# A change to a kernel

A Trainium2 kernel in raw Bass for eight cores. Each change is traced through the code before it is run; then its result is given, and at the end why.

## The inputs

From the reference program:

~~~python
D_MODEL = 1024
BATCH = 4
SEQ = 4096
DEPTH = 1
CHUNK = 64
N_META = 16
Q_BLOCK = 128
D_CONV = 512
CONV_WIDTH = 31
N_HEADS = 8
QK_NOPE = 64
QK_ROPE = 32
V_HEAD = 64
D_ATTN = N_HEADS * V_HEAD
Q_LORA = 384
KV_LORA = 256
ROPE_THETA = 10000.0
D_MIX = D_CONV + D_ATTN
D_IN = 2 * D_CONV + Q_LORA + KV_LORA + QK_ROPE
D_FF = 2816
FFN_CONV_WIDTH = 3
EPS = 1e-6
NEG = -1e30
def setup_inputs(seed: int = 0) -> dict:
    key = jax.random.key(seed)
    ks = jax.random.split(key, 24)
    f32 = jnp.float32
    def nrm(k, shape, scale):
        return jax.random.normal(k, shape, f32) * scale
    def gain(k, shape):
        return 1.0 + 0.02 * jax.random.normal(k, shape, f32)
    L = DEPTH
    return {
        'x': jax.random.normal(ks[0], (BATCH, SEQ, D_MODEL), f32),
        'meta_tokens': nrm(ks[1], (N_META, D_MODEL), 1.0),
        'mix_norm_g': gain(ks[2], (L, D_MODEL)),
        'w_in': nrm(ks[3], (L, D_MODEL, D_IN), D_MODEL ** -0.5),
        'q_norm_g': gain(ks[4], (L, Q_LORA)),
        'w_uq': nrm(ks[5], (L, Q_LORA, N_HEADS * (QK_NOPE + QK_ROPE)), Q_LORA ** -0.5),
        'kv_norm_g': gain(ks[6], (L, KV_LORA)),
        'w_ukv': nrm(ks[7], (L, KV_LORA, N_HEADS * (QK_NOPE + V_HEAD)), KV_LORA ** -0.5),
        'conv_w': nrm(ks[8], (L, CONV_WIDTH, D_CONV), CONV_WIDTH ** -0.5),
        'conv_b': nrm(ks[9], (L, D_CONV), 0.02),
        'conv_ln_g': gain(ks[10], (L, D_CONV)),
        'conv_ln_b': nrm(ks[11], (L, D_CONV), 0.02),
        'conv_out_g': gain(ks[12], (L, D_CONV)),
        'attn_out_g': gain(ks[13], (L, D_ATTN)),
        'w_out': nrm(ks[14], (L, D_MIX, D_MODEL), D_MIX ** -0.5),
        'ffn_norm_g': gain(ks[15], (L, D_MODEL)),
        'w_ffn_up': nrm(ks[16], (L, D_MODEL, 2 * D_FF), D_MODEL ** -0.5),
        'ffn_conv_w': nrm(ks[17], (L, FFN_CONV_WIDTH, 2 * D_FF), FFN_CONV_WIDTH ** -0.5),
        'ffn_conv_b': nrm(ks[18], (L, 2 * D_FF), 0.02),
        'w_ffn_down': nrm(ks[19], (L, D_FF, D_MODEL), D_FF ** -0.5),
        'final_norm_g': gain(ks[20], (D_MODEL,)),
    }
~~~

## The kernel

This version passes the check below. Parts that the changes do not touch are left out, as marked.

~~~python
import numpy as np
import ml_dtypes
from contextlib import ExitStack
import concourse.bass as bass
import concourse.mybir as mybir
from concourse.bass_utils import run_bass_kernel_spmd
F32 = mybir.dt.float32
BF = mybir.dt.bfloat16
AF = mybir.ActivationFunctionType
ALU = mybir.AluOpType
D = 1024
SEG = 512
SEGW = SEG + 2
NQ = 4 * SEGW
HALO = 32
NOWN = 2048
NPRE = 2048
NMETA = 16
NK = NPRE + NMETA + NOWN
KOWN = NPRE + NMETA
EPS = 1e-6
SCALE = 96 ** -0.5
NEGM = -30000.0
V_GOUT = 0
V_CB = 8
V_LG = V_CB + 16
V_LB = V_LG + 16
V_FW = V_LB + 16
V_FB = V_FW + 132
NV = V_FB + 44
class Arena:
    def __init__(self, nc, lo=16512, hi=229344):
        self.nc = nc
        self.lo = lo
        self.hi = hi
        self.n = 0
    def _size(self, shape, dt):
        n = 1
        for x in shape[1:]:
            n *= x
        b = n * (2 if dt == BF else 4)
        return (b + 31) // 32 * 32
    def up(self, name, shape, dt=F32):
        sz = self._size(shape, dt)
        off = self.lo
        self.lo += sz
        assert self.lo <= self.hi, ("SBUF overflow", name, self.lo, self.hi)
        self.n += 1
        return self.nc.alloc_sbuf_tensor_at("%s_%d" % (name, self.n), list(shape), dt, offset=off)
    def down(self, name, shape, dt=F32):
        sz = self._size(shape, dt)
        self.hi -= sz
        assert self.lo <= self.hi, ("SBUF overflow", name, self.lo, self.hi)
        self.n += 1
        return self.nc.alloc_sbuf_tensor_at("%s_%d" % (name, self.n), list(shape), dt, offset=self.hi)
def blocks_of(n, bs=128):
    return [(r, min(bs, n - r)) for r in range(0, n, bs)]
def build():
    nc = bass.Bass("TRN2", target_bir_lowering=False)
    es = ExitStack()
    def dram(name, shape, dt=F32, out=False):
        return nc.dram_tensor(name, list(shape), dt, kind="ExternalOutput" if out else "ExternalInput")
# ... lines 63 to 88 left out
    h1_d = nc.dram_tensor("h1_spill", [NOWN, D], F32, kind="Internal")
    A = Arena(nc)
# ... lines 91 to 94 left out
    phase_mean = cpat[:, 36:164]
    vecs = A.up("vecs", [128, NV])
# ... lines 97 to 108 left out
    ps = es.enter_context(nc.psum_tensor("ps", [128, 8, 512], F32))
# ... lines 110 to 120 left out
    R = A.up("R", [128, 16, 4, 136], BF)
    mark_R = A.lo
    T = A.up("T", [128, 16, 36, 32], BF)
# ... lines 124 to 131 left out
    uTh = A.up("uTh", [128, 4, 128], BF)
# ... lines 133 to 141 left out
    A.lo = mark_swT
    uT = A.up("uT", [128, 4, 4, 4, 128], BF)
    A.lo = mark_wuq
    xts += [A.up("xt%d" % (3 + i), [128, D]) for i in range(2)]
    NX = len(xts)
    A.lo = mark_R
# ... lines 148 to 159 left out
    wstage = [A.up("wst%d" % i, [128, 512]) for i in range(2)]
    A.lo, A.hi = mark1, top_hi
    y1 = A.up("y1", [128, 16, 128])
    ybf = A.up("ybf", [128, 16, 132], BF)
    ysq = A.up("ysq", [128, 16, 132], BF)
    cstat = A.up("cstat", [128, 3, 132])
    A.lo = mark1 + 24288
    y0 = A.up("y0", [128, 16, 132])
    y2 = A.up("y2", [128, 16, 128])
    ys = [y0, y1, y2, y0]
    A.lo = mark1 + 24288
    swsq = A.up("swsq", [128, 16, 132], BF)
    A.lo = mark_persist
    A.hi = top_hi
# ... lines 174 to 179 left out
    A.lo = top_hi - 4 * 4096
    gffn = A.up("gffn", [128, D])
    xt5 = [A.up("xt5_%d" % i, [128, D]) for i in range(3)]
    A.lo = mark_act + 4 * 4096
# ... lines 184 to 188 left out
    A.lo = mark_swT
    accs = [[A.up("acc%d_%d" % (i, z), [128, SEG]) for z in range(2)] for i in range(3)]
    sgs = [A.up("sg%d" % i, [128, SEG]) for i in range(2)]
    A.lo = nT2_lo = mark_persist + 4096
# ... lines 193 to 197 left out
    def sem(name):
        return es.enter_context(nc.semaphore(name))
# ... lines 200 to 222 left out
    def units_of(b):
        return [n for n in (kv_at.get(b), q_at.get(b)) if n is not None]
# ... lines 225 to 227 left out
    GL = []
# ... lines 229 to 232 left out
    def on_dve(b):
        return b < 17 and b % 2 == 1
    def n_dve(b):
        return sum(on_dve(x) for x in range(b))
    def n_act(b):
        return b - n_dve(b)
# ... lines 239 to 253 left out
    s_relh = sem("halo_phases_placed")
# ... lines 255 to 273 left out
    s_glu = sem("glu_done")
    END1 = [(s_nT, n_act(NB1)), (s_nTb, n_dve(NB1)), (s_latT, NU1), (s_lat, NU1), (s_glu, 20), (s_pltr, NU1), (s_pglu, 20), (s_nb, NB1)]
    CU = [(s, v) for s in range(3) for v in range(4)] + [(3, -1)] + [(3, v) for v in range(4)]
    STAT_AFTER = {5: 0, 9: 1, 13: 2}
    NORM_AFTER = {7: 0, 11: 1, 14: 2}
    s_pcv = sem("conv_product")
    s_y = sem("conv_biased")
    s_ybf = sem("conv_bf16")
    s_ysq = sem("conv_squared")
    s_pstat = sem("ln_sums")
    s_mean = sem("ln_mean_copied")
    s_m2a = sem("ln_mean_squared")
    s_var = sem("ln_var_steps")
    s_sq2 = sem("ln_root")
    s_rs = sem("ln_rstd")
    s_t1 = sem("ln_centred")
    s_t2 = sem("ln_scaled")
    s_hz = sem("ln_halo_steps")
# ... lines 292 to 295 left out
    s_rsT = sem("swish_rstd_placed")
    def last_conv_unit(s):
        return max(x for x, cu in enumerate(CU) if cu[0] == s)
    def tok_cols(tile, halo, kc, k, r):
        return halo[:, kc, :] if k < 0 else tile[:, kc, k * SEG + r:k * SEG + r + 128]
    s_ropeq = sem("ropeq_loaded")
# ... lines 302 to 307 left out
    v_cols = [kb * 128 for kb in range(16)] + [NPRE] + [KOWN + kb * 128 for kb in range(16)]
    def key_unit(pr, c0, eng):
        return ("K", pr, c0, NMETA if c0 == NPRE else SEG, eng)
    def value_unit(pr, i):
        return ("V", pr, v_sets[i], NMETA if i == 4 else 128, "dve")
    def query_unit(h, k):
        return ("Q", h, k, 8 if k < 0 else SEG, "dve")
    def attention_units(h):
        us = []
        hb = [(kb * 128, 128, kb) for kb in range(16)] + [(NPRE, NMETA, 16)] + [(KOWN + kb * 128, 128, 17 + kb) for kb in range(12)]
        for k in range(4):
            banks = []
            for j in range(k):
                banks += [[(j * 512 + r, 128, 96, j * 4 + r // 128, 0)] for r in range(0, 512, 128)]
                banks += [[(KOWN + j * 512 + r, 128, 96, 17 + j * 4 + r // 128, 0)] for r in range(0, 512, 128)]
            banks += [[(k * 512 + r, 128, 97, k * 4 + r // 128, 0)] for r in range(0, 512, 128)]
            dia = [(KOWN + k * 512 + 128 * d, 128, 105, 17 + k * 4 + d, 128 * d) for d in range(4)]
            banks += [[dia[0]], [dia[1], dia[3]], [(NPRE, NMETA, 96, 16, 0)], [dia[2]]]
            ng = len(banks) // 2
            for gi in range(ng):
                grp = []
                for bk in range(2):
                    c0 = 0
                    for (kc0, nk, K, bi, qo) in banks[2 * gi + bk]:
                        grp.append((kc0, nk, K, bi, qo, bk * 512 + c0))
                        c0 += SEG - qo
                us.append(("G", h, k, grp, gi == 0, gi == ng - 1))
            us.append(("E", h, k))
        us.append(("H", h, -1, hb, True, True))
        us.append(("E", h, -1))
        return us
    def evictions(un):
        return 1 if un[0] in ("V", "S") or (un[0] == "Q" and un[2] < 0) else 2 if un[0] == "K" else 3
    def spread(us, extra):
        out, done, g, spent = [], 0, 0, 0
        ng = sum(x[0] == "G" for x in us)
        total = sum(evictions(x) for x in extra)
        for x in us:
            out.append(x)
            if x[0] == "G":
                g += 1
                while done < len(extra) and spent * ng < total * g:
                    out.append(extra[done])
                    spent += evictions(extra[done])
                    done += 1
        return out + extra[done:]
    def slot_units(h, k):
        return [x for x in attention_units(h) if x[2] == k]
    def slot_supply(pr, h, k, eng):
        return [key_unit(pr, k * SEG, eng), query_unit(h, k), key_unit(pr, KOWN + k * SEG, eng), value_unit(pr, k), value_unit(pr, 5 + k)]
    U3 = slot_supply(0, 0, 0, "act") + [key_unit(0, NPRE, "act"), value_unit(0, 4)]
    for k in range(3):
        U3 += spread(slot_units(0, k), slot_supply(0, 0, k + 1, "act"))
    U3 += spread(slot_units(0, 3), [query_unit(0, -1)] + [query_unit(1, k) for k in (0, 1, 2, 3, -1)])
    U3 += slot_units(0, -1)
    for h in range(1, 8):
# ... lines 364 to 371 left out
        mixed = []
        for i in range(max(len(supply), len(more))):
            mixed += supply[i:i + 1] + more[2 * i:2 * i + 2]
        mixed += more[2 * max(len(supply), len(more)):]
        if h == 1:
            mixed = [y for i, x in enumerate(mixed) for y in ([("S", i // 4 - 1, None, None, "dve"), x] if i in (4, 8, 12, 16) else [x])]
        U3 += spread(attention_units(h), mixed)
    gidx, eidx, slot, nprod_at = {}, {}, {}, {}
    slot_user = []
# ... lines 381 to 409 left out
    NG, NE = len(gidx), len(eidx)
    bank7_before = {u: bank7[i - 1] for i, u in enumerate(bank7) if i >= 1}
    def needed(un):
        _, h, k, grp, first, last = un
        tiles = {(m[0] // SEG * SEG if m[0] < NPRE else NPRE if m[0] == NPRE else KOWN + (m[0] - KOWN) // SEG * SEG) for m in grp}
        us = [supply_of[("K", h // 2, c0)] for c0 in tiles] + [supply_of[("Q", h, k)]]
        return (max([act_at[x] for x in us if x in act_at], default=0), max([kv_at3[x] for x in us if x in kv_at3], default=0),
                max(q_at3[x] for x in us if x in q_at3))
    def needed_values(un):
        return max(kv_at3[supply_of[("V", un[1] // 2, m[2] if un[0] == "H" else m[3])]] for m in un[3])
# ... lines 420 to 434 left out
    NSP = [5, 6, 5]
    NPROD = len(nprod_at)
    DOWN_BANK = [4, 0, 2, 6]
    def up_bank(m):
        return 2 * ((m + 1) % 3)
    UPU = [(j, k) for j in range(22) for k in range(4)]
# ... lines 441 to 476 left out
    def sp_program(e):
# ... lines 478 to 480 left out
        for b, (src, row, nb, r0, g, kcol, wcol, ck, cq) in enumerate(B1):
# ... lines 482 to 488 left out
            if b == 3:
                e.dma_start(cpat[:], cpat_d.ap()).then_inc(s_cpat, 16)
                e.dma_start(vecs[:], vecs_d.ap()).then_inc(s_vecs, 16)
            if b == 5:
                e.dma_start(gq[:], gq_d.ap()).then_inc(s_gq, 16)
            if b == 29:
                e.wait_ge(s_glu, 4)
                for f in range(4):
                    for gm in range(4):
                        for i in range(4):
                            e.dma_start(R[f * 32:f * 32 + 32, 4 * i + gm, :, 0:8],
                                        uTh[gm * 32:gm * 32 + 32, i, f * 32:f * 32 + 32].rearrange("c (s n) -> c s n", s=4)).then_inc(s_relh, 16)
        for s in range(4):
            e.wait_ge(s_glu, 8 + 4 * s)
            for f in range(4):
                for gm in range(4):
                    e.dma_start(R[f * 32:f * 32 + 32, gm:16:4, s, 8:136], uT[gm * 32:gm * 32 + 32, :, s, f, :]).then_inc(s_rel[s], 16)
        for (s, v) in END1:
            e.wait_ge(s, v)
        for i in range(4):
            e.dma_start(KTs[i][64:96, :], krotT[:, :]).then_inc(s_msk, 16)
            e.dma_start(KTs[i][96:113, :], maskk_d.ap()).then_inc(s_msk, 16)
            e.dma_start(QTs[i][96:113, :, :].rearrange("p k c -> p (k c)"), maskq_d.ap()).then_inc(s_msk, 16)
# ... lines 512 to 522 left out
        for c in range(2):
            for g in range(16):
                e.dma_start(swH[g % 4 * 32:g % 4 * 32 + 32, g // 4, c:8:2], swHp[64 + 32 * c:96 + 32 * c, g, :], allow_slow_non_contiguous=True).then_inc(s_swT, 16)
        e.wait_ge(s_swr, 1)
        for f in range(4):
            for r in range(4):
                e.dma_start(statc[f * 32:f * 32 + 32, 2, 1 + r:17:4], rs_out[r * 32:r * 32 + 32, f:16:4], allow_slow_non_contiguous=True).then_inc(s_rsT, 16)
        for c in range(2):
            e.dma_start(statc[c:8:2, 2, 0:1], rs_out[0:4, 16 + c:17 + c]).then_inc(s_rsT, 16)
        for n in range(16):
            if n >= 2:
                e.wait_ge(s_wout, n - 1)
            kc, hf = n // 2, n % 2
            e.dma_start(wstage[n % 2][:], wout_d.ap()[:, kc, hf * 512:(hf + 1) * 512]).then_inc(s_wst[n % 2], 16)
        e.wait_ge(s_prod, NPROD)
        e.dma_start(gfin[:], gfin_d.ap()).then_inc(s_gains5, 16)
# ... lines 539 to 572 left out
    def pool_program(e):
# ... lines 574 to 577 left out
        for t in range(STEPS1):
            b = t - 6
            if 0 <= b < NB1:
                nb = B1[b][2]
                for n in units_of(b):
                    e.wait_ge(s_usq, n + 1)
                    e.tensor_scalar(statu[:nb, 3 * n + 1:3 * n + 2], statu[:nb, 3 * n:3 * n + 1], EPS, None, ALU.add).then_inc(s_ume, 1)
                    e.wait_ge(s_ume, n + 1)
                    e.tensor_tensor(statu[:nb, 3 * n + 2:3 * n + 3], statu[:nb, 3 * n + 1:3 * n + 2], mhalf[:nb, 0:1], ALU.pow).then_inc(s_urc, 1)
            b = t - 1
            if 0 <= b < NB1:
                nb = B1[b][2]
                e.wait_ge(s_xsq, b + 1)
                e.tensor_scalar(stat1[:nb, 3 * b + 1:3 * b + 2], stat1[:nb, 3 * b:3 * b + 1], EPS, None, ALU.add).then_inc(s_xme, 1)
                e.wait_ge(s_xme, b + 1)
                e.tensor_tensor(stat1[:nb, 3 * b + 2:3 * b + 3], stat1[:nb, 3 * b + 1:3 * b + 2], mhalf[:nb, 0:1], ALU.pow).then_inc(s_xrc, 1)
# ... lines 594 to 603 left out
        for (s, v) in END1:
            e.wait_ge(s, v)
        for x, (s, v) in enumerate(CU):
            if s >= 1 and x != 13:
                e.wait_ge(s_pstat, s)
            e.wait_ge(s_y, x + 1)
            if v < 0:
                e.tensor_copy(ybf[:, :, 128:132], ys[s][:, :, 128:132]).then_inc(s_ybf, 1)
            else:
                e.tensor_copy(ybf[:, 4 * v:4 * v + 4, 0:128], ys[s][:, 4 * v:4 * v + 4, 0:128]).then_inc(s_ybf, 1)
        e.wait_ge(s_pcv, 17)
        for i in range(2):
            e.memset(Vts[i][:, :, :, 64:65], 1.0).then_inc(s_mem3, 1)
        nw = 0
        for u in sorted(list(q_at3) + [s_at[s] - 10.5 for s in s_at] + [s_at[3] + 2.5]):
            if u == s_at[3] + 2.5:
                e.wait_ge(s_kvd, kv_at3[s_at[3]])
                e.tensor_tensor(rs_out[:, 0:16], rs_in[:, 0:16], mhalf[:, 0:1].broadcast_to([128, 16]), ALU.pow)
                e.tensor_tensor(rs_out[0:4, 16:18], rs_in[0:4, 16:18], mhalf[0:4, 0:1].broadcast_to([4, 2]), ALU.pow).then_inc(s_swr, 1)
                e.wait_ge(s_swr, 1)
                continue
# ... lines 625 to 639 left out
            QT = QTs[h % 4]
# ... lines 641 to 760 left out
                    mm = e.transpose(psb[:, b % 2, kc * 128:kc * 128 + nb], nbs[b % 2][:nb, kc * 128:(kc + 1) * 128], ident[:nb, :nb])
                mm.then_inc(s_ptr, 1)
    def pe_stats(e, s):
        w = 132 if s == 3 else 128
        e.wait_ge(s_ybf, last_conv_unit(s) + 1)
        e.wait_ge(s_ysq, last_conv_unit(s) + 1)
        if s >= 1:
            e.wait_ge(s_m2a, s)
            e.wait_ge(s_var, 2 * s)
        for g in range(16):
            e.matmul(ps[:, 5, 0:w], phase_mean, ybf[:, g, 0:w], start=(g == 0), stop=(g == 15), skip_group_check=True)
        for g in range(16):
            mm = e.matmul(ps[:, 5, 256:256 + w], phase_mean, ysq[:, g, 0:w], start=False, stop=(g == 15), skip_group_check=True)
        mm.then_inc(s_pstat, 1)
    def pe_stage2(e):
        e.wait_ge(s_nT, n_act(NB1))
        e.wait_ge(s_nTb, n_dve(NB1))
        e.wait_ge(s_latT, NU1)
        e.wait_ge(s_lat, NU1)
        e.wait_ge(s_relh, 16 * 64)
        for x, (s, v) in enumerate(CU):
            if v == 0:
                e.wait_ge(s_rel[s], 16 * 16)
            if s == 0:
                e.wait_ge(s_T, 4 * v + 4)
            if x >= 5:
                e.wait_ge(s_y, x - 4)
            if v < 0:
                for g in range(16):
                    for m in range(1, 9):
                        mm = e.matmul(ps[:, x % 5, g * 4:g * 4 + 4], T[:, g, 4 * m:4 * m + 4, :].rearrange("p a b -> p (a b)"), R[:, g, :, m - 1],
                                      start=(g == 0 and m == 1), stop=(m == 8), skip_group_check=True)
            else:
                for gi in range(4):
                    g = 4 * v + gi
                    for m in range(9):
                        mm = e.matmul(ps[:, x % 5, gi * 128:gi * 128 + 128], T[:, g, 4 * m:4 * m + 4, :].rearrange("p a b -> p (a b)"), R[:, g, s, m:m + 128],
                                      start=(gi == 0 and m == 0), stop=(m == 8), skip_group_check=True)
            mm.then_inc(s_pcv, 1)
            if x in STAT_AFTER:
                if x == 5:
                    e.wait_ge(s_cpat, 16)
                    e.wait_ge(s_plat, NU1)
                pe_stats(e, STAT_AFTER[x])
    def pe_attention(e):
        e.wait_ge(s_w3, 16 * 7)
        e.wait_ge(s_y, 17)
        e.wait_ge(s_glu, 20)
        have = [0, 0, 0, 0]
        for t in range(len(U3) + 4):
            u = t
            if u in nprod_at:
                un = U3[u]
                if u in slot:
                    r = slot[u]
                    bank = 2 * (r % 3)
                    if r >= 3:
                        v = slot_user[r - 3]
                        if v in gidx:
                            e.wait_ge(s_exp, gidx[v] + 1)
                        else:
                            e.wait_ge(s_pact, act_at[v])
# ... lines 823 to 857 left out
            elif u in gidx:
                r = slot[u]
                b0 = 2 * (r % 3)
                if gidx[u] == 0:
                    pe_stats(e, 3)
                if r % 3 == 2 and r < 6:
                    e.wait_ge(s_m2a, 4)
                    e.wait_ge(s_var, 8)
                if r >= 3:
                    v = slot_user[r - 3]
                    if v in gidx:
                        e.wait_ge(s_exp, gidx[v] + 1)
                    else:
                        e.wait_ge(s_pact, act_at[v])
                kind, h, k, grp, first, last = U3[u]
                KT, QT = KTs[h % 4], QTs[h % 4]
# ... lines 874 to 897 left out
            if u in gidx:
# ... lines 899 to 902 left out
                e.wait_ge(s_exp, g + 1)
                if g == 0:
                    e.wait_ge(s_mem3, 2)
                nv = needed_values(U3[u])
                if nv > have[3]:
                    e.wait_ge(s_kvd, nv)
                    have[3] = nv
# ... lines 910 to 960 left out
    def pe_up(e):
        for m in range(3, 88):
            pe_up_unit(e, m)
# ... lines 964 to 1002 left out
    def pe_program(e):
        pe_stage1(e)
        pe_stage2(e)
        pe_attention(e)
        pe_mix(e)
        pe_up(e)
        pe_down(e)
    def act_stage1(e):
        glu_at = {gl[4] + 1: m for m, gl in enumerate(GL)}
        for t in range(STEPS1):
            b = t - 8
            if 0 <= b < NB1:
                nb, kcol, wcol = B1[b][2], B1[b][5], B1[b][6]
                for n in units_of(b):
# ... lines 1017 to 1022 left out
                    else:
# ... lines 1024 to 1026 left out
                        else:
                            src = psb[:, tb, 0:384].rearrange("p (k t) -> p k t", k=3)
                            e.activation(cqnT[:, :, wcol:wcol + nb], src, AF.Copy).then_inc(s_latT, 1)
            if t in glu_at:
                m = glu_at[t]
                ntok = GL[m][3]
                e.wait_ge(s_pglu, m + 1)
                if m >= 2:
                    e.wait_ge(s_glu, m - 1)
                e.activation(sig_sb[m % 2][:, 0:ntok], ps[:, 7, 0:ntok], AF.Sigmoid).then_inc(s_sig, 1)
            b = t - 6
            if 0 <= b < NB1:
                nb = B1[b][2]
                for n in units_of(b):
                    w = 256 if U1[n][1] == "kv" else 384
                    e.wait_ge(s_plat, n + 1)
                    if n >= 1:
                        e.wait_ge(s_usq, n)
                    e.activation(junku[:nb, 0:w], ps[:nb, 4 + n % 2, 0:w], AF.Square, scale=w ** -0.5, accum_out=statu[:nb, 3 * n + 0:3 * n + 1]).then_inc(s_usq, 1)
            b = t - 4
            if 0 <= b < NB1 and not on_dve(b):
# ... lines 1048 to 1053 left out
                src = psb[:, b % 2, :].rearrange("p (k t) -> p k t", k=8)[:, :, 0:nb]
                e.activation(nTs[g % 3][:, :, r0:r0 + nb], src, AF.Copy).then_inc(s_nT, 1)
            b = t - 1
            if 0 <= b < NB1:
                nb = B1[b][2]
                e.wait_ge(s_x[b % NX], 16 * (b // NX + 1))
                if b >= 1:
                    e.wait_ge(s_xsq, b)
                e.activation(junk[:nb], xts[b % NX][:nb], AF.Square, scale=D ** -0.5, accum_out=stat1[:nb, 3 * b + 0:3 * b + 1]).then_inc(s_xsq, 1)
    def act_square_unit(e, x):
        s, v = CU[x]
        if s >= 1 and x != 13:
            e.wait_ge(s_pstat, s)
        e.wait_ge(s_y, x + 1)
        if v < 0:
            e.activation(ysq[:, :, 128:132], ys[s][:, :, 128:132], AF.Square).then_inc(s_ysq, 1)
        else:
            e.activation(ysq[:, 4 * v:4 * v + 4, 0:128], ys[s][:, 4 * v:4 * v + 4, 0:128], AF.Square).then_inc(s_ysq, 1)
    def act_root(e, s):
        w = 132 if s == 3 else 128
        e.wait_ge(s_var, 2 * s + 2)
        e.activation(cstat[:, 1, 0:w], cstat[:, 1, 0:w], AF.Sqrt).then_inc(s_sq2, 1)
    def act_moments(e, s):
        w = 132 if s == 3 else 128
        e.wait_ge(s_pstat, s + 1)
        if s >= 1:
            e.wait_ge(s_t1, 2 * s)
            e.wait_ge(s_rs, s)
        e.activation(cstat[:, 0, 0:w], ps[:, 5, 0:w], AF.Copy).then_inc(s_mean, 1)
        e.activation(cstat[:, 1, 0:w], ps[:, 5, 0:w], AF.Square).then_inc(s_m2a, 1)
    def act_swish(e, s):
        for g in range(16):
            if g % 8 == 0:
                e.wait_ge(s_t2, 2 * s + g // 8 + 1)
            e.activation(R[:, g, s, 8:136], ys[s][:, g, 0:128], AF.Silu, bias=vecs[:, V_LB + g:V_LB + g + 1],
                         scale=vecs[:, V_LG + g:V_LG + g + 1]).then_inc(s_sw, 1)
        if s == 3:
            e.wait_ge(s_hz, 2)
            e.activation(swHp[:], ys[s][:, :, 128:132], AF.Silu).then_inc(s_swh, 1)
    def act_stage2(e):
        for (s, v) in END1:
            e.wait_ge(s, v)
        e.wait_ge(s_vecs, 16)
        for x in range(6):
            act_square_unit(e, x)
        act_moments(e, 0)
        act_square_unit(e, 6)
        act_root(e, 0)
        act_square_unit(e, 7)
        act_swish(e, 0)
        act_square_unit(e, 8)
        act_square_unit(e, 9)
        act_moments(e, 1)
        act_square_unit(e, 10)
        act_root(e, 1)
        act_square_unit(e, 11)
        act_swish(e, 1)
        act_square_unit(e, 12)
        act_square_unit(e, 13)
        act_moments(e, 2)
        act_square_unit(e, 14)
        act_root(e, 2)
        act_square_unit(e, 15)
        act_square_unit(e, 16)
    def act_attention(e):
        for u, un in enumerate(U3):
            if u in gidx and gidx[u] == 0:
                act_moments(e, 3)
                act_root(e, 3)
            if u in gidx and gidx[u] == 4:
                act_swish(e, 2)
                act_swish(e, 3)
            if u in act_at:
                _, pr, c0, n, eng = un
                e.wait_ge(s_prod, nprod_at[u])
                for i in range(2):
                    ev = e.activation(KTs[2 * pr % 4 + i][0:64, c0:c0 + n], ps[64 * i:64 * i + 64, 2 * (slot[u] % 3), 0:n], AF.Copy)
                ev.then_inc(s_pact, 1)
                continue
            if un[0] not in ("G", "H"):
                continue
            kind, h, k, grp, first, last = un
            g = gidx[u]
            b0 = 2 * (slot[u] % 3)
            e.wait_ge(s_qk, g + 1)
            if kind == "H":
                if h >= 1:
                    e.wait_ge(s_pv, pv_halo[h - 1])
                e.activation(PTh[:].rearrange("p b c -> p (b c)")[:, 0:232], ps[:, b0, 0:232], AF.Exp, scale=SCALE).then_inc(s_exp, 1)
            else:
                w = grp[-1][5] + SEG - grp[-1][4]
                nk = max(m[1] for m in grp)
                if g >= 3:
                    e.wait_ge(s_pv, g - 2)
                e.activation(PTs[g % 3][:nk, 0:w], ps[:nk, b0:b0 + 2, :].rearrange("p b c -> p (b c)")[:, 0:w], AF.Exp, scale=SCALE).then_inc(s_exp, 1)
    def act_mix(e):
        for (s, v) in END3:
            e.wait_ge(s, v)
        for t in range(NF1 + 4):
            n = t
            if n < NF1:
                nb = F1B[n][2]
                src = ohal[:, :] if n == 0 else otok[:, n - 1, :]
                if n >= 1:
                    e.wait_ge(s_osq, n)
                e.activation(junko[:nb], src, AF.Square, scale=512 ** -0.5, accum_out=statc[:nb, 0, 17 + n:18 + n]).then_inc(s_osq, 1)
                e.wait_ge(s_osq, n + 1)
                e.activation(statc[:nb, 1, 17 + n:18 + n], statc[:nb, 0, 17 + n:18 + n], AF.Identity, bias=EPS).then_inc(s_oms, 1)
# ... lines 1162 to 1222 left out
    def act_program(e):
        act_stage1(e)
        act_stage2(e)
        act_attention(e)
        act_mix(e)
        act_up(e)
        act_down(e)
    def dve_stage1(e):
        e.wait_ge(s_ident, 16)
        glu_at = {gl[4] + 1: m for m, gl in enumerate(GL)}
        for t in range(STEPS1):
# ... lines 1234 to 1244 left out
            if 0 <= b < NB1:
                nb, ck, cq = B1[b][2], B1[b][7], B1[b][8]
                for n in units_of(b):
# ... lines 1248 to 1252 left out
                    if kind == "kv":
# ... lines 1254 to 1266 left out
                        e.wait_ge(s_rope, 6 * k + 5)
                        e.tensor_tensor(kr[:nb, 16:32], rtmp[:nb, 2, :], rtmp[:nb, 3, :], ALU.add).then_inc(s_rope, 1)
                        e.scalar_tensor_tensor(latkv[k % 2][:nb, 0:256], ps[:nb, bank, 0:256], statu[:nb, 3 * n + 2:3 * n + 3], gkv[:nb], ALU.mult, ALU.mult).then_inc(s_lat, 1)
                    else:
# ... lines 1271 to 1297 left out
            if 6 <= t < 22:
                e.tensor_tensor(T[:, t - 6, :, :], chan_eye.unsqueeze(1).broadcast_to([128, 36, 32]),
                                wtab[:, t - 6, :].unsqueeze(2).broadcast_to([128, 36, 32]), ALU.mult).then_inc(s_T, 1)
    def dve_variance(e, s):
        w = 132 if s == 3 else 128
        e.wait_ge(s_m2a, s + 1)
        e.tensor_tensor(cstat[:, 1, 0:w], ps[:, 5, 256:256 + w], cstat[:, 1, 0:w], ALU.subtract).then_inc(s_var, 1)
        e.wait_ge(s_var, 2 * s + 1)
        e.tensor_scalar(cstat[:, 1, 0:w], cstat[:, 1, 0:w], EPS, None, ALU.add).then_inc(s_var, 1)
    def dve_norm(e, s):
        w = 132 if s == 3 else 128
        e.wait_ge(s_sq2, s + 1)
        e.wait_ge(s_mean, s + 1)
        e.reciprocal(cstat[:, 2, 0:w], cstat[:, 1, 0:w]).then_inc(s_rs, 1)
        for hf in range(2):
            y = ys[s][:, 8 * hf:8 * hf + 8, 0:w]
            e.tensor_tensor(y, y, cstat[:, 0, 0:w].unsqueeze(1).broadcast_to([128, 8, w]), ALU.subtract).then_inc(s_t1, 1)
        e.wait_ge(s_rs, s + 1)
        e.wait_ge(s_t1, 2 * s + 2)
        for hf in range(2):
            y = ys[s][:, 8 * hf:8 * hf + 8, 0:w]
            e.tensor_tensor(y, y, cstat[:, 2, 0:w].unsqueeze(1).broadcast_to([128, 8, w]), ALU.mult).then_inc(s_t2, 1)
        if s == 3:
            yh = ys[s][:, :, 128:132]
            e.wait_ge(s_t2, 8)
            e.tensor_tensor(yh, yh, vecs[:, V_LG:V_LG + 16].unsqueeze(2).broadcast_to([128, 16, 4]), ALU.mult).then_inc(s_hz, 1)
            e.wait_ge(s_hz, 1)
            e.tensor_tensor(yh, yh, vecs[:, V_LB:V_LB + 16].unsqueeze(2).broadcast_to([128, 16, 4]), ALU.add).then_inc(s_hz, 1)
    def dve_stage2(e):
        for (s, v) in END1:
            e.wait_ge(s, v)
        e.wait_ge(s_vecs, 16)
        for x, (s, v) in enumerate(CU):
            e.wait_ge(s_pcv, x + 1)
            if x == 12:
                e.wait_ge(s_sw, 16)
            if v < 0:
                e.tensor_tensor(ys[s][:, :, 128:132], ps[:, x % 5, 0:64].rearrange("p (g s) -> p g s", s=4),
                                vecs[:, V_CB:V_CB + 16].unsqueeze(2).broadcast_to([128, 16, 4]), ALU.add).then_inc(s_y, 1)
            else:
                e.tensor_tensor(ys[s][:, 4 * v:4 * v + 4, 0:128], ps[:, x % 5, :].rearrange("p (g n) -> p g n", g=4),
                                vecs[:, V_CB + 4 * v:V_CB + 4 * v + 4].unsqueeze(2).broadcast_to([128, 4, 128]), ALU.add).then_inc(s_y, 1)
            if x in STAT_AFTER:
                dve_variance(e, STAT_AFTER[x])
            if x in NORM_AFTER:
                dve_norm(e, NORM_AFTER[x])
    def dve_attention(e):
        e.wait_ge(s_pcv, 17)
        e.wait_ge(s_sw, 32)
        first_group = min(gidx)
        for t in range(len(U3) + 5):
            if t == first_group + 1:
                dve_variance(e, 3)
                dve_norm(e, 3)
            u = t - 4
            if u in eidx:
                _, h, k = U3[u]
                n = eidx[u]
                bank = 6
                if n == 0:
                    e.wait_ge(s_pstat, 4)
                    e.wait_ge(s_sw, 32)
                if k < 0 and h == 0:
                    e.wait_ge(s_swh, 1)
                rd = rden[n % 2]
                e.wait_ge(s_pv, sum(1 for x in gidx if x < u))
                if k < 0:
                    e.reciprocal(rd[0:8, 0:1], ps[0:8, bank, 64:65]).then_inc(s_orc, 1)
                    e.wait_ge(s_orc, n + 1)
                    e.tensor_scalar(ohal[:, h * 64:(h + 1) * 64], ps[0:8, bank, 0:64], rd[0:8, 0:1], None, ALU.mult).then_inc(s_omul, 1)
                else:
                    pv = ps[:, bank, 0:260].rearrange("p (q d) -> p q d", q=4)
                    e.reciprocal(rd[:, :], pv[:, :, 64]).then_inc(s_orc, 1)
                    e.wait_ge(s_orc, n + 1)
                    e.tensor_tensor(otok[:, 4 * k:4 * k + 4, h * 64:(h + 1) * 64], pv[:, :, 0:64], rd[:, :].unsqueeze(2).broadcast_to([128, 4, 64]), ALU.mult).then_inc(s_omul, 1)
            u = t - 1
            if u in kv_at3 or u in q_at3:
# ... lines 1375 to 1396 left out
                else:
# ... lines 1398 to 1400 left out
                    QT = QTs[h % 4]
# ... lines 1402 to 1501 left out
    def dve_program(e):
        dve_stage1(e)
        dve_stage2(e)
        dve_attention(e)
        dve_mix(e)
        dve_up(e)
        dve_down(e)
# ... lines 1509 to 1516 left out
def _rows(v, n):
    return np.ascontiguousarray(np.asarray(v, np.float32).reshape(n, 128).T)
ORDER = np.arange(512).reshape(4, 32, 4).transpose(0, 2, 1).reshape(512)
HORDER = np.arange(32).reshape(8, 4).T
def _prep_shared(inp):
# ... lines 1522 to 1525 left out
    vecs = np.zeros((128, NV), np.float32)
    gout = np.concatenate([f(inp["conv_out_g"])[0], f(inp["attn_out_g"])[0]])
    vecs[:, V_GOUT:V_GOUT + 8] = _rows(gout, 8)
    phased = lambda v: np.tile(np.asarray(v, np.float32).reshape(16, 32).T, (4, 1))
# ... lines 1530 to 1542 left out
    cpat[:, 0:32] = np.tile(np.eye(32), (4, 1))
# ... lines 1544 to 1570 left out
    lk = np.tile(ORDER, 4) // 64
# ... lines 1572 to 1578 left out
def _cs_table(pos, nblk_rows):
    inv = 1.0 / (10000.0 ** (np.arange(0, 32, 2, dtype=np.float32) / np.float32(32)))
    inv = inv.astype(np.float32)
    out = np.zeros((128, len(pos), 32), np.float32)
    for b, p in enumerate(pos):
        ang = (np.asarray(p, np.float32)[:, None] * inv[None, :]).astype(np.float32)
        out[:len(p), b, 0:16] = np.cos(ang)
        out[:len(p), b, 16:32] = np.sin(ang)
    return out
# ... lines 1588 to 1621 left out
def core_slice(exp, c):
    b, p = c // 2, c % 2
    return np.concatenate([exp[b, (2 * k + p) * 512:(2 * k + p + 1) * 512] for k in range(4)], axis=0)
_NC_CACHE = {}
# ... lines 1626 to 1644 left out
~~~

## The check

Each version is built for the chip and then run in the instruction-level simulator with its race detector on. The run must end, and the outputs must be finite and agree with the reference within bounds. A version can fail by a data race, a semaphore race, a deadlock, NaN or inf, wrong values, a read of memory that it has not written, or a refusal by the build. The simulator fills memory that was never written with NaN and refuses most reads of bytes that still belong to an earlier tile.

## Change 1, to the kernel above

~~~diff
--- before.py
+++ after.py
@@ -160,8 +160,10 @@
     wstage = [A.up("wst%d" % i, [128, 512]) for i in range(2)]
     A.lo, A.hi = mark1, top_hi
     y1 = A.up("y1", [128, 16, 128])
-    ybf = A.up("ybf", [128, 16, 132], BF)
-    ysq = A.up("ysq", [128, 16, 132], BF)
+    ybf = A.up("ybf", [128, 6, 4, 128], BF)
+    ysq = A.up("ysq", [128, 6, 4, 128], BF)
+    ybh = A.up("ybh", [128, 16, 4], BF)
+    ysh = A.up("ysh", [128, 16, 4], BF)
     cstat = A.up("cstat", [128, 3, 132])
     A.lo = mark1 + 24288
     y0 = A.up("y0", [128, 16, 132])
@@ -274,8 +276,14 @@
     s_glu = sem("glu_done")
     END1 = [(s_nT, n_act(NB1)), (s_nTb, n_dve(NB1)), (s_latT, NU1), (s_lat, NU1), (s_glu, 20), (s_pltr, NU1), (s_pglu, 20), (s_nb, NB1)]
     CU = [(s, v) for s in range(3) for v in range(4)] + [(3, -1)] + [(3, v) for v in range(4)]
-    STAT_AFTER = {5: 0, 9: 1, 13: 2}
-    NORM_AFTER = {7: 0, 11: 1, 14: 2}
+    STAT_AFTER = {5: 0, 9: 1, 12: 2}
+    s_ysp = sem("conv_squared_pool")
+    def on_pool(x):
+        return CU[x][1] in (1, 3)
+    def squares(x, pool):
+        return sum(on_pool(y) == pool for y in range(x + 1))
+    def slot_free(s, v):
+        return (4 * s + v - 6) // 4 + 1
     s_pcv = sem("conv_product")
     s_y = sem("conv_biased")
     s_ybf = sem("conv_bf16")
@@ -355,8 +363,10 @@
         return [x for x in attention_units(h) if x[2] == k]
     def slot_supply(pr, h, k, eng):
         return [key_unit(pr, k * SEG, eng), query_unit(h, k), key_unit(pr, KOWN + k * SEG, eng), value_unit(pr, k), value_unit(pr, 5 + k)]
-    U3 = slot_supply(0, 0, 0, "act") + [key_unit(0, NPRE, "act"), value_unit(0, 4)]
-    for k in range(3):
+    U3 = [key_unit(0, 0, "act"), query_unit(0, 0), key_unit(0, KOWN, "act"), value_unit(0, 0)]
+    U3 += spread(slot_units(0, 0), [key_unit(0, NPRE, "act"), value_unit(0, 5), value_unit(0, 4), key_unit(0, SEG, "act"), query_unit(0, 1)])
+    U3 += [key_unit(0, KOWN + SEG, "act"), value_unit(0, 1), value_unit(0, 6)]
+    for k in range(1, 3):
         U3 += spread(slot_units(0, k), slot_supply(0, 0, k + 1, "act"))
     U3 += spread(slot_units(0, 3), [query_unit(0, -1)] + [query_unit(1, k) for k in (0, 1, 2, 3, -1)])
     U3 += slot_units(0, -1)
@@ -373,8 +383,8 @@
         for i in range(max(len(supply), len(more))):
             mixed += supply[i:i + 1] + more[2 * i:2 * i + 2]
         mixed += more[2 * max(len(supply), len(more)):]
-        if h == 1:
-            mixed = [y for i, x in enumerate(mixed) for y in ([("S", i // 4 - 1, None, None, "dve"), x] if i in (4, 8, 12, 16) else [x])]
+        if h == 2:
+            mixed = [y for i, x in enumerate(mixed) for y in ([("S", i // 3 - 1, None, None, "dve"), x] if i in (3, 6, 9, 12) else [x])]
         U3 += spread(attention_units(h), mixed)
     gidx, eidx, slot, nprod_at = {}, {}, {}, {}
     slot_user = []
@@ -491,13 +501,12 @@
                 e.dma_start(vecs[:], vecs_d.ap()).then_inc(s_vecs, 16)
             if b == 5:
                 e.dma_start(gq[:], gq_d.ap()).then_inc(s_gq, 16)
-            if b == 29:
-                e.wait_ge(s_glu, 4)
-                for f in range(4):
-                    for gm in range(4):
-                        for i in range(4):
-                            e.dma_start(R[f * 32:f * 32 + 32, 4 * i + gm, :, 0:8],
-                                        uTh[gm * 32:gm * 32 + 32, i, f * 32:f * 32 + 32].rearrange("c (s n) -> c s n", s=4)).then_inc(s_relh, 16)
+            e.wait_ge(s_glu, 4)
+            for f in range(4):
+                for gm in range(4):
+                    for i in range(4):
+                        e.dma_start(R[f * 32:f * 32 + 32, 4 * i + gm, :, 0:8],
+                                    uTh[gm * 32:gm * 32 + 32, i, f * 32:f * 32 + 32].rearrange("c (s n) -> c s n", s=4)).then_inc(s_relh, 16)
         for s in range(4):
             e.wait_ge(s_glu, 8 + 4 * s)
             for f in range(4):
@@ -604,13 +613,16 @@
         for (s, v) in END1:
             e.wait_ge(s, v)
         for x, (s, v) in enumerate(CU):
-            if s >= 1 and x != 13:
-                e.wait_ge(s_pstat, s)
+            if v >= 0 and 4 * s + v >= 6:
+                e.wait_ge(s_pstat, slot_free(s, v))
             e.wait_ge(s_y, x + 1)
             if v < 0:
-                e.tensor_copy(ybf[:, :, 128:132], ys[s][:, :, 128:132]).then_inc(s_ybf, 1)
+                e.tensor_copy(ybh[:], ys[s][:, :, 128:132]).then_inc(s_ybf, 1)
             else:
-                e.tensor_copy(ybf[:, 4 * v:4 * v + 4, 0:128], ys[s][:, 4 * v:4 * v + 4, 0:128]).then_inc(s_ybf, 1)
+                y = ys[s][:, 4 * v:4 * v + 4, 0:128]
+                e.tensor_copy(ybf[:, (4 * s + v) % 6, :, :], y).then_inc(s_ybf, 1)
+                if on_pool(x):
+                    e.tensor_tensor(ysq[:, (4 * s + v) % 6, :, :], y, y, ALU.mult).then_inc(s_ysp, 1)
         e.wait_ge(s_pcv, 17)
         for i in range(2):
             e.memset(Vts[i][:, :, :, 64:65], 1.0).then_inc(s_mem3, 1)
@@ -761,16 +773,19 @@
                     mm = e.transpose(psb[:, b % 2, kc * 128:kc * 128 + nb], nbs[b % 2][:nb, kc * 128:(kc + 1) * 128], ident[:nb, :nb])
                 mm.then_inc(s_ptr, 1)
     def pe_stats(e, s):
-        w = 132 if s == 3 else 128
-        e.wait_ge(s_ybf, last_conv_unit(s) + 1)
-        e.wait_ge(s_ysq, last_conv_unit(s) + 1)
+        x = last_conv_unit(s)
+        e.wait_ge(s_ybf, x + 1)
+        e.wait_ge(s_ysq, squares(x, False))
+        e.wait_ge(s_ysp, squares(x, True))
         if s >= 1:
             e.wait_ge(s_m2a, s)
             e.wait_ge(s_var, 2 * s)
-        for g in range(16):
-            e.matmul(ps[:, 5, 0:w], phase_mean, ybf[:, g, 0:w], start=(g == 0), stop=(g == 15), skip_group_check=True)
-        for g in range(16):
-            mm = e.matmul(ps[:, 5, 256:256 + w], phase_mean, ysq[:, g, 0:w], start=False, stop=(g == 15), skip_group_check=True)
+        for (c0, full, halo) in ((0, ybf, ybh), (256, ysq, ysh)):
+            for g in range(16):
+                mm = e.matmul(ps[:, 6, c0:c0 + 128], phase_mean, full[:, (4 * s + g // 4) % 6, g % 4, :], start=(c0 == 0 and g == 0), stop=(g == 15), skip_group_check=True)
+            if s == 3:
+                for g in range(16):
+                    mm = e.matmul(ps[:, 6, c0 + 128:c0 + 132], phase_mean, halo[:, g, :], start=False, stop=(g == 15), skip_group_check=True)
         mm.then_inc(s_pstat, 1)
     def pe_stage2(e):
         e.wait_ge(s_nT, n_act(NB1))
@@ -804,7 +819,7 @@
                 pe_stats(e, STAT_AFTER[x])
     def pe_attention(e):
         e.wait_ge(s_w3, 16 * 7)
-        e.wait_ge(s_y, 17)
+        e.wait_ge(s_y, 16)
         e.wait_ge(s_glu, 20)
         have = [0, 0, 0, 0]
         for t in range(len(U3) + 4):
@@ -859,10 +874,8 @@
                 r = slot[u]
                 b0 = 2 * (r % 3)
                 if gidx[u] == 0:
+                    e.wait_ge(s_y, 17)
                     pe_stats(e, 3)
-                if r % 3 == 2 and r < 6:
-                    e.wait_ge(s_m2a, 4)
-                    e.wait_ge(s_var, 8)
                 if r >= 3:
                     v = slot_user[r - 3]
                     if v in gidx:
@@ -903,6 +916,8 @@
                 e.wait_ge(s_exp, g + 1)
                 if g == 0:
                     e.wait_ge(s_mem3, 2)
+                    e.wait_ge(s_m2a, 4)
+                    e.wait_ge(s_var, 8)
                 nv = needed_values(U3[u])
                 if nv > have[3]:
                     e.wait_ge(s_kvd, nv)
@@ -1062,13 +1077,13 @@
                 e.activation(junk[:nb], xts[b % NX][:nb], AF.Square, scale=D ** -0.5, accum_out=stat1[:nb, 3 * b + 0:3 * b + 1]).then_inc(s_xsq, 1)
     def act_square_unit(e, x):
         s, v = CU[x]
-        if s >= 1 and x != 13:
-            e.wait_ge(s_pstat, s)
+        if v >= 0 and 4 * s + v >= 6:
+            e.wait_ge(s_pstat, slot_free(s, v))
         e.wait_ge(s_y, x + 1)
         if v < 0:
-            e.activation(ysq[:, :, 128:132], ys[s][:, :, 128:132], AF.Square).then_inc(s_ysq, 1)
+            e.activation(ysh[:], ys[s][:, :, 128:132], AF.Square).then_inc(s_ysq, 1)
         else:
-            e.activation(ysq[:, 4 * v:4 * v + 4, 0:128], ys[s][:, 4 * v:4 * v + 4, 0:128], AF.Square).then_inc(s_ysq, 1)
+            e.activation(ysq[:, (4 * s + v) % 6, :, :], ys[s][:, 4 * v:4 * v + 4, 0:128], AF.Square).then_inc(s_ysq, 1)
     def act_root(e, s):
         w = 132 if s == 3 else 128
         e.wait_ge(s_var, 2 * s + 2)
@@ -1079,8 +1094,8 @@
         if s >= 1:
             e.wait_ge(s_t1, 2 * s)
             e.wait_ge(s_rs, s)
-        e.activation(cstat[:, 0, 0:w], ps[:, 5, 0:w], AF.Copy).then_inc(s_mean, 1)
-        e.activation(cstat[:, 1, 0:w], ps[:, 5, 0:w], AF.Square).then_inc(s_m2a, 1)
+        e.activation(cstat[:, 0, 0:w], ps[:, 6, 0:w], AF.Copy).then_inc(s_mean, 1)
+        e.activation(cstat[:, 1, 0:w], ps[:, 6, 0:w], AF.Square).then_inc(s_m2a, 1)
     def act_swish(e, s):
         for g in range(16):
             if g % 8 == 0:
@@ -1094,34 +1109,30 @@
         for (s, v) in END1:
             e.wait_ge(s, v)
         e.wait_ge(s_vecs, 16)
-        for x in range(6):
-            act_square_unit(e, x)
+        act_square_unit(e, 0)
+        act_square_unit(e, 2)
+        act_square_unit(e, 4)
         act_moments(e, 0)
         act_square_unit(e, 6)
         act_root(e, 0)
-        act_square_unit(e, 7)
         act_swish(e, 0)
         act_square_unit(e, 8)
-        act_square_unit(e, 9)
         act_moments(e, 1)
         act_square_unit(e, 10)
         act_root(e, 1)
-        act_square_unit(e, 11)
         act_swish(e, 1)
         act_square_unit(e, 12)
+        act_moments(e, 2)
         act_square_unit(e, 13)
-        act_moments(e, 2)
-        act_square_unit(e, 14)
         act_root(e, 2)
         act_square_unit(e, 15)
-        act_square_unit(e, 16)
     def act_attention(e):
         for u, un in enumerate(U3):
             if u in gidx and gidx[u] == 0:
+                act_swish(e, 2)
                 act_moments(e, 3)
                 act_root(e, 3)
-            if u in gidx and gidx[u] == 4:
-                act_swish(e, 2)
+            if u in gidx and gidx[u] == 5:
                 act_swish(e, 3)
             if u in act_at:
                 _, pr, c0, n, eng = un
@@ -1301,28 +1312,34 @@
     def dve_variance(e, s):
         w = 132 if s == 3 else 128
         e.wait_ge(s_m2a, s + 1)
-        e.tensor_tensor(cstat[:, 1, 0:w], ps[:, 5, 256:256 + w], cstat[:, 1, 0:w], ALU.subtract).then_inc(s_var, 1)
+        e.tensor_tensor(cstat[:, 1, 0:w], ps[:, 6, 256:256 + w], cstat[:, 1, 0:w], ALU.subtract).then_inc(s_var, 1)
         e.wait_ge(s_var, 2 * s + 1)
         e.tensor_scalar(cstat[:, 1, 0:w], cstat[:, 1, 0:w], EPS, None, ALU.add).then_inc(s_var, 1)
-    def dve_norm(e, s):
+    def dve_centre(e, s):
         w = 132 if s == 3 else 128
         e.wait_ge(s_sq2, s + 1)
         e.wait_ge(s_mean, s + 1)
         e.reciprocal(cstat[:, 2, 0:w], cstat[:, 1, 0:w]).then_inc(s_rs, 1)
         for hf in range(2):
             y = ys[s][:, 8 * hf:8 * hf + 8, 0:w]
+            if hf == 0:
+                e.wait_ge(s_ysq, squares(last_conv_unit(s), False))
+                e.wait_ge(s_ysp, squares(last_conv_unit(s), True))
+                e.wait_ge(s_ybf, last_conv_unit(s) + 1)
             e.tensor_tensor(y, y, cstat[:, 0, 0:w].unsqueeze(1).broadcast_to([128, 8, w]), ALU.subtract).then_inc(s_t1, 1)
-        e.wait_ge(s_rs, s + 1)
-        e.wait_ge(s_t1, 2 * s + 2)
-        for hf in range(2):
-            y = ys[s][:, 8 * hf:8 * hf + 8, 0:w]
-            e.tensor_tensor(y, y, cstat[:, 2, 0:w].unsqueeze(1).broadcast_to([128, 8, w]), ALU.mult).then_inc(s_t2, 1)
-        if s == 3:
-            yh = ys[s][:, :, 128:132]
-            e.wait_ge(s_t2, 8)
-            e.tensor_tensor(yh, yh, vecs[:, V_LG:V_LG + 16].unsqueeze(2).broadcast_to([128, 16, 4]), ALU.mult).then_inc(s_hz, 1)
-            e.wait_ge(s_hz, 1)
-            e.tensor_tensor(yh, yh, vecs[:, V_LB:V_LB + 16].unsqueeze(2).broadcast_to([128, 16, 4]), ALU.add).then_inc(s_hz, 1)
+    def dve_scale(e, s, hf):
+        w = 132 if s == 3 else 128
+        if hf == 0:
+            e.wait_ge(s_rs, s + 1)
+            e.wait_ge(s_t1, 2 * s + 2)
+        y = ys[s][:, 8 * hf:8 * hf + 8, 0:w]
+        e.tensor_tensor(y, y, cstat[:, 2, 0:w].unsqueeze(1).broadcast_to([128, 8, w]), ALU.mult).then_inc(s_t2, 1)
+    def dve_halo_gain(e):
+        yh = ys[3][:, :, 128:132]
+        e.wait_ge(s_t2, 8)
+        e.tensor_tensor(yh, yh, vecs[:, V_LG:V_LG + 16].unsqueeze(2).broadcast_to([128, 16, 4]), ALU.mult).then_inc(s_hz, 1)
+        e.wait_ge(s_hz, 1)
+        e.tensor_tensor(yh, yh, vecs[:, V_LB:V_LB + 16].unsqueeze(2).broadcast_to([128, 16, 4]), ALU.add).then_inc(s_hz, 1)
     def dve_stage2(e):
         for (s, v) in END1:
             e.wait_ge(s, v)
@@ -1337,10 +1354,15 @@
             else:
                 e.tensor_tensor(ys[s][:, 4 * v:4 * v + 4, 0:128], ps[:, x % 5, :].rearrange("p (g n) -> p g n", g=4),
                                 vecs[:, V_CB + 4 * v:V_CB + 4 * v + 4].unsqueeze(2).broadcast_to([128, 4, 128]), ALU.add).then_inc(s_y, 1)
-            if x in STAT_AFTER:
-                dve_variance(e, STAT_AFTER[x])
-            if x in NORM_AFTER:
-                dve_norm(e, NORM_AFTER[x])
+            if x in (6, 10, 13):
+                dve_variance(e, (x - 5) // 4 if x < 13 else 2)
+            if x in (7, 11, 14):
+                dve_centre(e, (x - 7) // 4 if x < 14 else 2)
+            if x in (7, 11):
+                dve_scale(e, (x - 7) // 4, 0)
+                dve_scale(e, (x - 7) // 4, 1)
+        dve_scale(e, 2, 0)
+        dve_scale(e, 2, 1)
     def dve_attention(e):
         e.wait_ge(s_pcv, 17)
         e.wait_ge(s_sw, 32)
@@ -1348,7 +1370,12 @@
         for t in range(len(U3) + 5):
             if t == first_group + 1:
                 dve_variance(e, 3)
-                dve_norm(e, 3)
+            if t == first_group + 3:
+                dve_centre(e, 3)
+            if t in (first_group + 4, first_group + 5):
+                dve_scale(e, 3, t - first_group - 4)
+            if t == first_group + 6:
+                dve_halo_gain(e)
             u = t - 4
             if u in eidx:
                 _, h, k = U3[u]
~~~

### Trace

1. Hunks in order.
 - Arena: `ybf`, `ysq` become `[128, 6, 4, 128]` rings; `ybh`, `ysh` are new.
 - Constants: `STAT_AFTER` entry 13 becomes 12; `NORM_AFTER` goes; `s_ysp`, `on_pool`, `squares`, `slot_free` are new.
 - `U3`: first-slot supply is interleaved with group units; the "S" units move from h 1 to h 2.
 - `sp_program`: the halo placement of `uTh` into `R` loses `if b == 29:`.
 - `pool_program`: copies into ring slots, and squares for odd v.
 - `pe_stats`: bank 5 becomes bank 6, with separate halo matmuls.
 - `pe_attention`: `s_y` 17 becomes 16, then 17 before `pe_stats(e, 3)`; the `s_m2a`/`s_var` wait moves to the first value product.
 - ACT: even units only, bank 6, reordered.
 - DVE: `dve_norm` is split into centre, scale and halo gain.

2. Space. y1 takes 16*128*4 = 8192 bytes per partition. `ybf` and `ysq` take 6*4*128*2 = 6144 each, `ybh` and `ysh` 128 each, `cstat` 3*132*4 = 1584. The sum is 22320, and the next tensor begins at `mark1 + 24288`. No overlap with y0.

3. Ring reuse. Token index i = 4s+v uses slot i % 6, and `slot_free` gives (i-6)//4 + 1. Index 6 reuses slot 0 of index 0 (s = 0) and waits `s_pstat` 1. Index 9 follows index 3 (s = 0) and gets 1. Index 10 follows index 4 (s = 1) and gets 2. Index 15 follows index 9 (s = 2) and gets 3. Each count names the statistics pass that reads the old contents.

4. Does a statistics pass wait for something that sits behind it? `pe_stats(e, 2)` at x = 12 needs `s_ybf` 12, and `squares(11, False)` = `squares(11, True)` = 6. Those are units 0 to 11; unit 10 waits for `s_pstat` 2, produced after x = 9 from units up to 7. It also needs `s_m2a` 2 and `s_var` 4; the DVE variance of s = 1 comes at x = 10, and PE has already issued unit 10. No cycle here.

5. Bank 6 before stage 2. Could a stage 1 reader still use it when `pe_stats(e, 0)` writes at x = 5? PE has by then passed `e.wait_ge(s_y, x - 4)` = 1, and DVE gives the first `s_y` only after all END1 waits, `s_glu` 20 among them. Stage 1 lines naming bank 6 are not printed, but that chain covers the finished GLU products.

6. The SP hunk, by indentation. The block loop is `for b, (src, row, nb, r0, g, kcol, wcol, ck, cq) in enumerate(B1):` at eight columns. `if b == 5:` sits at twelve. The new `e.wait_ge(s_glu, 4)` and `for f in range(4):` also sit at twelve, while the following `for s in range(4):` sits at eight. So the wait and the 64 DMAs are in the loop body and run on every trip, from b = 0 onward, where before only trip 29 ran them.

7. Trip b = 0 on SP: the omitted lines 482 to 488 run for this block, the two `if` tests are false, and then SP stops at `s_glu` >= 4. Trip 1 is not reached until four GLU increments arrive. Can they arrive from block 0 alone?
 A GLU unit passes through ACT: `e.wait_ge(s_pglu, m + 1)` and then the sigmoid that increments `s_sig`. PE forms the product from normalised, transposed tokens; ACT evicts block 0 into `nTs` at `b = t - 4`, so t = 4, because `on_dve(0)` is false.

8. ACT by hand. At t = 1, `b = t - 1` = 0 waits for `s_x[0]` 16 and squares block 0. At t = 2, b = 1 and ACT executes `e.wait_ge(s_x[b % NX], 16 * (b // NX + 1))`, that is `s_x[1]` >= 16. NX is `len(xts)`; two tensors are appended to an existing list with names from index 3, which points to five, so `s_x[1]` belongs to block 1. Its load belongs to SP trip 1, behind the wait. ACT therefore never comes to t = 4, `nTs` never receives block 0, and no GLU unit that needs it can complete.

9. Could another queue supply block 1? The load lines are omitted, but the SP loop unpacks `src, row, nb` for each block and pool's printed stage 1 steps hold only arithmetic. Even if other queues took some blocks, any block SP loads at trip 1, 2 or later stays behind the gate. Could the halo tokens be block 0, so that the first GLU units need nothing else? Even then the eviction at t = 4 stands behind the ACT waits for blocks 1 and 2 at t = 2 and t = 3. Any other position in B1 makes the dependence worse. Also, `cpat` and `vecs` are issued by SP only at b == 3, and `gq` at b == 5, all behind the same gate.

10. The cycle: SP trip 0 waits for `s_glu`; `s_glu` needs the ACT sigmoid and eviction; ACT waits for `s_x[1]`; `s_x[1]` needs SP trip 1. Nothing outside this ring increments these semaphores in the printed lines. Were the ring somehow passed, later trips would repeat the `R` halo writes and `s_relh` would run far past 16*64, but that point comes after the block.

11. Remaining places. The mean and mean-square sums share bank 6: the start flag is set only on the first matmul of the pass, and later columns have clear bits and overwrite. The Trainium skill's PSUM page states that one first matmul clears the whole bank's written bits on the 32-partition quadrants its output touches, here all four, so the 128-column offsets and the halo columns 128 to 131 and 384 to 387 are sound. Reusing bank 6 for value products is guarded by `e.wait_ge(s_m2a, 4)` and `e.wait_ge(s_var, 8)` at g == 0.
 In-place centring of y is guarded by `s_ysq`, `s_ysp` and `s_ybf` in `dve_centre`. Pool's new square reads and writes SBUF only, which is legal for it.

12. Weighing: the ring, bank and in-place changes close on printed waits. The halo placement inside the block loop stops SP on its first trip on every schedule, before stage 2 starts. The forecast is a run that does not end: SP, ACT and everything behind them wait in a ring. The only uncertainty is the omitted load lines.

Verdict before the run: it deadlocks (chance of passing: 4 in 100).

### Result

The version deadlocked.

~~~text
DeadlockException: Deadlock detected!
simulate(): machine quiescent with 5 timeline(s) still parked — deadlock:
  Core 0: DVE waits for PL, PL waits for ACT, ACT waits for SP, SP waits for DVE.
  Core 0: DVE is stuck at I-17334 (EventSemaphore, just before kernel.py:1305): x_rstd (Sem126) is 1 and must be >= 2. PL I-3084 (TensorTensor, kernel.py:602) would add 1, but comes 3 instructions after I-3081, where PL is stuck; 32 more instructions would add to it.
  Core 0: PL is stuck at I-3081 (EventSemaphore, just before kernel.py:600): x_squared (Sem124) is 1 and must be >= 2. ACT I-14808 (Activation, kernel.py:1077) would add 1, but comes 2 instructions after I-14806, where ACT is stuck; 32 more instructions would add to it.
  Core 0: ACT is stuck at I-14806 (EventSemaphore, just before kernel.py:1077): x_loaded1 (Sem111) is 0 and must be >= 16. SP I-238 (DMACopy, kernel.py:495) would add 16, but comes 65 instructions after I-173, where SP is stuck; 6 more instructions would add to it.
  Core 0: SP is stuck at I-173 (EventSemaphore, just before kernel.py:508): glu_done (Sem141) is 0 and must be >= 4. DVE I-17615 (TensorTensor, kernel.py:1250) would add 1, but comes 281 instructions after I-17334, where DVE is stuck; 19 more instructions would add to it.
  Core 0: PE is stuck at I-4156 (EventSemaphore, just before kernel.py:773): x_normed (Sem127) is 1 and must be >= 2. DVE I-17335 (TensorScalarPtr, kernel.py:1305) would add 1, but comes 1 instruction after I-17334, where DVE is stuck; 32 more instructions would add to it.
~~~

## Trying a fix

Steps 6 to 10 found it: SP stops at `glu_done` 0 of 4, so `x_loaded1` stays 0 of 16 for ACT, and PL, DVE and PE park behind it. The repair must place the halo once, after all loads are issued, hence below the block loop.

~~~diff
--- before.py
+++ after.py
@@ -502,10 +502,10 @@
             if b == 5:
                 e.dma_start(gq[:], gq_d.ap()).then_inc(s_gq, 16)
-            e.wait_ge(s_glu, 4)
-            for f in range(4):
-                for gm in range(4):
-                    for i in range(4):
-                        e.dma_start(R[f * 32:f * 32 + 32, 4 * i + gm, :, 0:8],
-                                    uTh[gm * 32:gm * 32 + 32, i, f * 32:f * 32 + 32].rearrange("c (s n) -> c s n", s=4)).then_inc(s_relh, 16)
+        e.wait_ge(s_glu, 4)
+        for f in range(4):
+            for gm in range(4):
+                for i in range(4):
+                    e.dma_start(R[f * 32:f * 32 + 32, 4 * i + gm, :, 0:8],
+                                uTh[gm * 32:gm * 32 + 32, i, f * 32:f * 32 + 32].rearrange("c (s n) -> c s n", s=4)).then_inc(s_relh, 16)
         for s in range(4):
             e.wait_ge(s_glu, 8 + 4 * s)
~~~

SP now issues every block load before it waits for `s_glu` 4, so the ring is open. The 64 copies run once and give `s_relh` exactly 16*64, which PE awaits before the convolution. The later wait for 8 stands behind them without a cycle. The risk is a fault that the deadlock hid: bank 6 in stage 1, the reordered `U3` or an alias in left-out lines. The printed waits close, so a pass is likely. Chance of passing: 84 in 100.

The patched version failed with a data race.

~~~text
RaceCondition: Single-core race (core 0)
WRITE(QT1_58_100) without proper synchronization with prior op READ(uTh_33_75) that updates halo_phases_placed to 208, but this WRITE only waited on halo_phases_placed >= 0. Both are SDMA packets (numbered per (queue, engine) ring, over the whole run, in the order their producers registered them): prior is packets on HWDGE queue of SP (qSPDynamicHW) engines 0,1,2,3,4,5,6,7,8,9,10,11,12,13,14,15 (#53 on engine 0); current is packets on HWDGE queue of SP (qSPDynamicHW) engines 0 (#174 on engine 0): the two DMAs spray these bytes over their engines differently (or the simulator does not know whic [cut]
[cut]
~~~

### A second try, on top of the first

The first fault is gone, but the first patch fell short. The message sets the SP write of `QT1` against the SP read of `uTh` that brings `halo_phases_placed` to 208, the 13th of 64 copies; the write waited for 0. The writer is likely the `maskq_d` load into `QTs[1]`. The rings of different engines are not ordered. In the passing kernel the copies stood at b == 29, ahead of that trip's and later block loads; packets behind them on their rings bump `s_x`, ACT waits for it, and SP waits for END1. That is likely what ordered the reads. Below the loop no block load follows. A wait on `s_relh` before the masks would cover SP only; the guard `if b == 29:` restores the order for every queue.

~~~diff
--- before.py
+++ after.py
@@ -502,10 +502,11 @@
             if b == 5:
                 e.dma_start(gq[:], gq_d.ap()).then_inc(s_gq, 16)
-        e.wait_ge(s_glu, 4)
-        for f in range(4):
-            for gm in range(4):
-                for i in range(4):
-                    e.dma_start(R[f * 32:f * 32 + 32, 4 * i + gm, :, 0:8],
-                                uTh[gm * 32:gm * 32 + 32, i, f * 32:f * 32 + 32].rearrange("c (s n) -> c s n", s=4)).then_inc(s_relh, 16)
+            if b == 29:
+                e.wait_ge(s_glu, 4)
+                for f in range(4):
+                    for gm in range(4):
+                        for i in range(4):
+                            e.dma_start(R[f * 32:f * 32 + 32, 4 * i + gm, :, 0:8],
+                                        uTh[gm * 32:gm * 32 + 32, i, f * 32:f * 32 + 32].rearrange("c (s n) -> c s n", s=4)).then_inc(s_relh, 16)
         for s in range(4):
             e.wait_ge(s_glu, 8 + 4 * s)
~~~

The stage 1 queue of SP is again that of the passing kernel: one placement of 64 copies, `s_relh` ends at 1024, and the last block loads follow it. Stage 1 is otherwise untouched by the change, so both messages should go. What remains is the risk that the ring slots, bank 6 or the reordered `U3` hide a further fault; the printed waits for them close. Chance of passing: 87 in 100.

The patched version passed the check.

The passing run confirms that the change holds with `if b == 29:` restored (not run on a chip). That cures both faults and gives up only the SP hunk; no other hunk was tested alone.

The first try's "after all loads are issued" is false: at trip 29 later loads still follow. Its "The printed waits close" was refuted by the race. The second try's "ahead of that trip's and later block loads" is false for that trip. The first message puts the load at kernel.py:495, above the copies at line 508, so trip 29's load is issued before the copies and only the loads of later trips follow them. Its "would cover SP only" makes a wait on `s_relh` before the masks sound insufficient. PE already has `e.wait_ge(s_relh, 16 * 64)`, and the printed stage 2 writes of DVE, Pool and ACT follow PE's products, so that wait may have been enough. The ordering through left-out load lines remains a guess.

## Why change 1 failed

An in-order queue cannot reach an increment that stands behind a wait which needs that increment. This follows from the code and the first message. Before the change, the same wait ran only at trip 29, after the earlier blocks' loads had been issued.

The first try showed a second rule. A DMA that overwrites bytes which an earlier DMA reads needs an order after that read. Within one ring a later packet's write comes after an earlier packet's read, but nothing is ordered across engines, over which a DMA's packets may be spread. SP's own program order is therefore not enough. Before the change, the block loads issued behind the `uTh` copies likely carried that order into END1, which SP awaits before its mask loads; the load lines are left out. Copies placed below the loop have no such load behind them.

A chip would hang too on the deadlocked version (not run): the hang-debugging page of the Trainium skill names unsatisfiable dependencies and semaphore waits as a cause of hangs.

The trace in hindsight. The forecast was right. Step 6 decided it, by reading the indentation; steps 7, 8 and 10 followed it to ACT's missing block 1.

Step 1 is false in "even units only": ACT squares units 0, 2, 4, 6, 8, 10, 12, 13 and 15, and 13 and 15 are odd. By v it fails as well, since unit 12 has v = -1.

Step 10's ring is right but short: it goes from SP through ACT, while the message's cycle also passes Pool and DVE, and DVE makes the `glu_done` increments.

Steps 7 to 9 rested partly on left-out load and GLU lines. The message settles the load: SP feeds `x_loaded1` from behind the wait.

The trace did not ask what orders the `uTh` reads before SP's later writes. That question mattered once the first try moved the copies. The patched version's pass agrees with step 12 that the ring and bank changes close.

To carry over. When a change removes a guard such as `if b == 29:` around a wait inside an engine's loop, check the indentation of what remains, and ask whether the first trip's wait needs work that later trips on that same queue must supply. Before moving DMAs out of such a loop, ask also which later transfers and waits ordered their reads before the next writer of those bytes.
